# Two-layer hybrid network forward pass with weights streamed through four slots

A Trainium2 kernel in raw Bass, and a series of changes to it. Each change is traced through the code, then its result is given.

The kernel keeps the activations in SBUF and streams weight units through four slots. For each unit, SP loads `raw[r]`, Activation copies it to `whi[r]` in the float32r type, Pool subtracts to give the remainder `wlo[r]`, and PE multiplies with both parts. Per-slot semaphores order this ring: `loaded` for the load, `hi_done` for the copy, `lo_done` for the subtract and `w_used` for PE's release, and Activation runs `AHEAD` units in front of PE. Vector instructions and, apart from the copies in `split_hi`, Activation's compute instructions go through `Chained`, which makes each wait for the one before it, while PSUM banks carry `full` and `free` counters. The program is built twice, so that the first build records how much each counter grows per loop trip and the second turns waits inside loops into expressions of the loop register.

## The inputs

The reference program's inputs, by name, type and shape:

~~~text
x: float32 [1, 512, 1024]
ffn1_norm: float32 [2, 1024]
ffn1_w_gate: float32 [2, 1024, 2816]
ffn1_w_up: float32 [2, 1024, 2816]
ffn1_w_down: float32 [2, 2816, 1024]
mix_norm: float32 [2, 1024]
w_in: float32 [2, 1024, 3328]
gmlp_v_norm: float32 [2, 256]
gmlp_w_s: float32 [2, 4, 128, 128]
gmlp_b_s: float32 [2, 4, 128]
conv_w: float32 [2, 3, 256]
ret_gn: float32 [2, 512]
w_out: float32 [2, 1024, 1024]
ffn2_norm: float32 [2, 1024]
ffn2_w_gate: float32 [2, 1024, 2816]
ffn2_w_up: float32 [2, 1024, 2816]
ffn2_w_down: float32 [2, 2816, 1024]
final_norm: float32 [1024]
mem_2: float32 [1, 256, 1024]
positions_2: int32 [1, 512]
ev_norm_2: float32 [1, 1024]
ev_w_in_2: float32 [1, 1024, 928]
ev_pool_w_2: float32 [1, 4, 128, 128]
ev_pool_scale_2: float32 [1, 512]
ev_q_norm_2: float32 [1, 256]
ev_w_q_up_2: float32 [1, 256, 768]
ev_kv_norm_2: float32 [1, 128]
ev_w_kv_up_2: float32 [1, 128, 1024]
ev_w_out_2: float32 [1, 1024, 1024]
od_norm_2: float32 [1, 1024]
od_w_in_2: float32 [1, 1024, 2048]
od_conv_w_2: float32 [1, 4, 1024]
od_conv_b_2: float32 [1, 1024]
od_w_rgate_2: float32 [1, 4, 256, 256]
od_b_rgate_2: float32 [1, 1024]
od_w_igate_2: float32 [1, 4, 256, 256]
od_b_igate_2: float32 [1, 1024]
od_lambda_2: float32 [1, 1024]
od_w_out_2: float32 [1, 1024, 1024]
xa_norm_x_2: float32 [2, 1024]
xa_norm_mem_2: float32 [2, 1024]
xa_w_q_2: float32 [2, 1024, 1024]
xa_w_kv_2: float32 [2, 1024, 2048]
xa_w_o_2: float32 [2, 1024, 1024]
ffn_norm_2: float32 [2, 1024]
ffn_w_gate_up_2: float32 [2, 1024, 5632]
ffn_w_down_2: float32 [2, 2816, 1024]
final_norm_2: float32 [1024]
~~~

## The kernel

This version passes the check below. Parts that the changes do not touch are left out, as marked.

~~~python
from contextlib import ExitStack, contextmanager
import numpy as np
import concourse.bass as bass
from concourse import mybir
F32 = mybir.dt.float32
F32R = mybir.dt.float32r
I32 = mybir.dt.int32
ALU = mybir.AluOpType
ACT = mybir.ActivationFunctionType
AX = mybir.AxisListType
ENG = mybir.EngineType
P = 128
SEQ = 512
D = 1024
KD = D // P
NB = SEQ // P
D_FF = 2816
KF = D_FF // P
DEPTH = 2
EPS = 1e-6
UNIT = KD * P
SLOTS = 4
AHEAD = 2
MEM = 256
NEG = -1e30
C_HEADS = 4
MLA_HEADS = 8
NOPE = 64
ROPE = 32
QK = NOPE + ROPE
XH = 4
LRU_HEADS = 4
LRU_C = 8.0
def column_plan():
    layer = {}
    at = 0
    for name, n in (("ffn1", 8), ("mix", 8), ("ffn2", 8), ("next", 8), ("vnorm", 2), ("conv", 6), ("gn", 4)):
        layer[name] = at
        at += n
    layer["all"] = at
    rest = {}
    at = 0
    for name, n in (("first", 8), ("final1", 8), ("ev", 8), ("qn", 2), ("kvn", 1), ("pool", 4), ("od", 8),
                    ("cw", 32), ("cb", 8), ("br", 8), ("bi", 8), ("lam", 8), ("xax", 16), ("xam", 16),
                    ("ffn", 16), ("final2", 8), ("freq", 1), ("phase", 1), ("sign", 1)):
        rest[name] = at
        at += n
    rest["all"] = at
    return layer, rest
LCOL, RCOL = column_plan()
class Counter:
    def __init__(self, prog, name, handle=None):
        self.prog, self.name, self.h, self.n = prog, name, handle, 0
    def inc(self, ins, by=1):
        ins.then_inc(self.h, by)
        self.n += by
        for chain in self.prog.chains:
            if chain.open is ins:
                chain.open, chain.last = None, {self.name}
        return ins
    def value(self, plus=0, div=1):
        v = (self.n + plus) // div
        for reg, adds in self.prog.frames:
            s = adds.get(self.name, 0)
            assert s % div == 0
            if s:
                v = reg * (s // div) + v
        return v
    def wait(self, eng):
        v = self.value()
        if not isinstance(v, int) or v > 0:
            eng.wait_ge(self.h, v)
class Chained:
    def __init__(self, prog, eng, name):
        self.prog, self.eng, self.name = prog, eng, name
        self.open, self.last = None, set()
        self.wait_ge = eng.wait_ge
        self.dma_start = eng.dma_start
    def issue(self, op, args, kw):
        self.close()
        for name in sorted(self.last):
            self.prog.sem(name).wait(self.eng)
        self.open = op(*args, **kw)
        return self.open
    def close(self):
        if self.open is not None:
            self.prog.sem(self.name + "_chain").inc(self.open)
    def activation(self, *a, **k):
        return self.issue(self.eng.activation, a, k)
    def tensor_tensor(self, *a, **k):
        return self.issue(self.eng.tensor_tensor, a, k)
    def tensor_scalar(self, *a, **k):
        return self.issue(self.eng.tensor_scalar, a, k)
    def scalar_tensor_tensor(self, *a, **k):
        return self.issue(self.eng.scalar_tensor_tensor, a, k)
    def tensor_tensor_scan(self, *a, **k):
        return self.issue(self.eng.tensor_tensor_scan, a, k)
    def tensor_copy(self, *a, **k):
        return self.issue(self.eng.tensor_copy, a, k)
    def tensor_reduce(self, *a, **k):
        return self.issue(self.eng.tensor_reduce, a, k)
    def reduce_max(self, *a, **k):
        return self.issue(self.eng.reduce_max, a, k)
    def reciprocal(self, *a, **k):
        return self.issue(self.eng.reciprocal, a, k)
    def memset(self, *a, **k):
        return self.issue(self.eng.memset, a, k)
class Bank:
    def __init__(self, prog, n):
        self.t = prog.keep(prog.nc.psum_tensor(f"bank{n}", [P, 512], F32))
        self.full = prog.sem(f"bank{n}_full")
        self.free = prog.sem(f"bank{n}_free")
class Program:
    def __init__(self, nc, ctx, strides):
        self.nc, self.ctx = nc, ctx
        self.strides, self.counters, self.frames, self.loops = strides, {}, [], 0
        self.chains = []
    def chained(self, eng, name):
        self.chains.append(Chained(self, eng, name))
        return self.chains[-1]
    def keep(self, cm):
        return self.ctx.enter_context(cm)
    def sem(self, name):
        if name not in self.counters:
            self.counters[name] = Counter(self, name, self.keep(self.nc.semaphore(name)))
        return self.counters[name]
    @contextmanager
    def loop(self, n):
        adds = self.strides.setdefault(self.loops, {})
        self.loops += 1
        for chain in self.chains:
            chain.close()
            chain.last |= adds.get(chain.name, set())
        before = {k: c.n for k, c in self.counters.items()}
        with self.nc.Fori(0, n, engines=(ENG.PE, ENG.Activation, ENG.DVE)) as i:
            self.frames.append((i, dict(adds)))
            yield i
            for chain in self.chains:
                chain.close()
                adds[chain.name] = set(chain.last)
            self.frames.pop()
        for k, c in self.counters.items():
            start = before.get(k, 0)
            adds[k] = c.n - start
            c.n = start + n * adds[k]
def build(nc, T, strides, turns):
    with ExitStack() as ctx:
        g = Program(nc, ctx, strides)
        pe, sp, pool = nc.tensor, nc.sync, nc.gpsimd
        act, dve = g.chained(nc.scalar, "act"), g.chained(nc.vector, "dve")
        sem = g.sem
        def sb(name, cols, dt=F32, stack=ctx):
            return stack.enter_context(nc.sbuf_tensor(name, [P, cols], dt))
        x = sb("x", KD * SEQ)
        gxh, gxl = sb("gxh", KD * SEQ, F32R), sb("gxl", KD * SEQ, F32R)
        raw = [sb(f"raw{r}", UNIT) for r in range(SLOTS)]
        whi = [sb(f"whi{r}", UNIT, F32R) for r in range(SLOTS)]
        wlo = [sb(f"wlo{r}", UNIT, F32R) for r in range(SLOTS)]
        R = sb("R", SEQ)
        acc = sb("acc", SEQ)
        sq, xs, sd = sb("sq", SEQ), sb("xs", SEQ), sb("sd", SEQ)
        ones, ident = sb("ones", P), sb("ident", P)
        lcol, rcol = sb("lcol", LCOL["all"]), sb("rcol", RCOL["all"])
        banks = [Bank(g, n) for n in range(8)]
        ring = [0]
        def next_bank():
            ring[0] += 1
            return banks[(ring[0] - 1) % 4]
        def rc(name, j=0, n=1):
            return rcol[:, RCOL[name] + j:RCOL[name] + j + n]
        def lc(name, j=0, n=1):
            return lcol[:, LCOL[name] + j:LCOL[name] + j + n]
        def seq(t, k, n=SEQ):
            return t[:, k * n:(k + 1) * n]
        def dyn(t, k, n=SEQ):
            return t[:, bass.ds(k * n, n)]
        def need(eng, *names):
            for n in names:
                sem(n).wait(eng)
        units = g.counters["units"] = Counter(g, "units")
        loaded = [g.keep(nc.semaphore(f"loaded{r}")) for r in range(SLOTS)]
        hi_done = [g.keep(nc.semaphore(f"hi_done{r}")) for r in range(SLOTS)]
        lo_done = [g.keep(nc.semaphore(f"lo_done{r}")) for r in range(SLOTS)]
        w_used = [g.keep(nc.semaphore(f"w_used{r}")) for r in range(SLOTS)]
        def emit_stream():
            with nc.Fori(0, turns, engines=(ENG.SP,)) as q:
                for r in range(SLOTS):
                    sp.wait_ge(lo_done[r], q)
                    sp.dma_start(raw[r][:, :], T["stream"][q * SLOTS + r]).then_inc(loaded[r], 16)
            with nc.Fori(0, turns, engines=(ENG.Pool,)) as q:
                for r in range(SLOTS):
                    pool.wait_ge(hi_done[r], q + 1)
                    pool.tensor_tensor(wlo[r][:, :], raw[r][:, :], whi[r][:, :].bitcast(F32),
                                       ALU.subtract).then_inc(lo_done[r], 1)
        def split_hi(ahead):
            r, q = (units.n + ahead) % SLOTS, units.value(ahead, SLOTS)
            act.wait_ge(loaded[r], q * 16 + 16)
            if not isinstance(q, int) or q > 0:
                act.wait_ge(w_used[r], q)
            nc.scalar.activation(whi[r][:, :], raw[r][:, :], ACT.Copy).then_inc(hi_done[r], 1)
        def open_unit(lo=True):
            split_hi(AHEAD)
            r, q = units.n % SLOTS, units.value(0, SLOTS)
            pe.wait_ge(hi_done[r], q + 1)
            if lo:
                pe.wait_ge(lo_done[r], q + 1)
            return r, q
        def close_unit(r, q, last):
            last.then_inc(w_used[r], 1)
            units.n += 1
            return lambda eng: eng.wait_ge(w_used[r], q + 1)
        def skip_unit():
            r, q = open_unit()
            pe.sem_inc(w_used[r], 1)
            units.n += 1
        def unit_into(out, pairs, first=True, last=True):
            r, q = open_unit(lo=False)
            for k, (h, l) in enumerate(pairs):
                w = seq(whi[r], k, P)
                pe.matmul(out, w, h, start=first and k == 0, stop=False)
                pe.matmul(out, w, l, start=False, stop=False)
            pe.wait_ge(lo_done[r], q + 1)
            for k, (h, l) in enumerate(pairs):
                mm = pe.matmul(out, seq(wlo[r], k, P), h, start=False, stop=last and k == len(pairs) - 1)
            return close_unit(r, q, mm)
        gx = [(seq(gxh, k), seq(gxl, k)) for k in range(KD)]
        def project(pairs=None, n=SEQ):
            b = next_bank()
            b.free.wait(pe)
            return b, unit_into(b.t[:, 0:n], pairs or gx)
        def product3(out, r, cols, h, l, first, last):
            pe.matmul(out, whi[r][:, cols], h, start=first, stop=False)
            pe.matmul(out, whi[r][:, cols], l, start=False, stop=False)
            return pe.matmul(out, wlo[r][:, cols], h, start=False, stop=last)
        def split(src, hi, lo, name):
            sem("hi").inc(dve.tensor_scalar(hi, src, 1.0, None, ALU.mult))
            need(dve, "hi")
            sem(name).inc(dve.tensor_tensor(lo, src, hi.bitcast(F32), ALU.subtract))
        def times(out, a, b, name):
            return sem(name).inc(dve.tensor_tensor(out, a, b, ALU.mult))
        blocks = sb("blocks", P)
        causal = sb("causal", P)
        for t in (ones, blocks, causal):
            sem("fill").inc(pool.memset(t[:, :], 1.0))
        sem("fill").inc(pool.memset(ident[:, :], 0.0))
        need(pool, "fill")
        sem("masks").inc(pool.affine_select(out=ident[:, :], in_=ident[:, :], compare_op=ALU.not_equal,
                                            fill=1.0, base=0, pattern=[[-1, P]], channel_multiplier=1))
        sem("masks").inc(pool.affine_select(out=causal[:, :], in_=causal[:, :], compare_op=ALU.is_ge,
                                            fill=0.0, base=0, pattern=[[1, P]], channel_multiplier=-1))
        sem("zero").inc(dve.memset(sd[:, 0:64], 0.0))
        need(dve, "zero", "fill")
        sem("blocks").inc(dve.tensor_copy(blocks[0:64, 64:P], sd[0:64, 0:64]))
        sem("blocks").inc(dve.tensor_copy(blocks[64:P, 0:64], sd[64:P, 0:64]))
        sem("x_load").inc(sp.dma_start(rcol[:, :], T["rcols"]), 16)
        sem("x_load").inc(sp.dma_start(x[:, :].rearrange("p (k t) -> p k t", k=KD),
                                       T["xT"].rearrange("(k p) t -> p k t", p=P)), 16)
        need(pe, "masks", "blocks")
        need(dve, "masks", "blocks")
        for u in range(AHEAD):
            split_hi(u)
        def new_tile(m, gains, col, wait_xs):
            gain = gains[:, bass.ds(m + col, 1)]
            wait_xs(act)
            need(act, "acc")
            sem("sq").inc(act.activation(sq[:, :], xs[:, :], ACT.Square))
            wait_xs(dve)
            sem("gxh").inc(dve.tensor_scalar(dyn(gxh, m), xs[:, :], gain, None, ALU.mult))
            sem("x").inc(dve.tensor_scalar(dyn(x, m), xs[:, :], 1.0, None, ALU.mult))
            need(dve, "gxh")
            sem("gx").inc(dve.scalar_tensor_tensor(dyn(gxl, m), xs[:, :], gain, dyn(gxh, m).bitcast(F32),
                                                   ALU.mult, ALU.subtract))
            need(dve, "sq", "acc")
            sem("acc").inc(dve.tensor_tensor(acc[:, :], acc[:, :], sq[:, :], ALU.add))
        def clear_acc():
            banks[7].full.wait(dve)
            need(dve, "lcol")
            sem("acc").inc(dve.memset(acc[:, :], 0.0))
        def rstd(dst, squares, ready, width, n=SEQ):
            b = banks[7]
            b.free.wait(pe)
            need(pe, ready)
            b.full.inc(pe.matmul(b.t[:, 0:n], ones[:, :], squares, start=True, stop=True))
            b.full.wait(act)
            need(act, "rstd")
            b.free.inc(act.activation(sd[:, 0:n], b.t[:, 0:n], ACT.Sqrt, bias=EPS, scale=1.0 / width))
            b.free.wait(dve)
            sem("rstd").inc(dve.reciprocal(dst, sd[:, 0:n]))
        def norm_x():
            rstd(R[:, :], acc[:, :], "acc", D)
        def need_norm():
            need(pe, "gx")
            need(dve, "rstd")
        def residual(pairs, ready, scale, gains, col):
            per = -(-len(pairs) // KD)
            clear_acc()
            with g.loop(2) as i:
                need(pe, ready)
                for mm in range(4):
                    b = next_bank()
                    b.free.wait(pe)
                    for u in range(per):
                        done = unit_into(b.t[:, :], pairs[u * KD:(u + 1) * KD], u == 0, u == per - 1)
                    m = i * 4 + mm
                    done(dve)
                    need(dve, "sq", "x")
                    b.free.inc(dve.scalar_tensor_tensor(xs[:, :], b.t[:, :], scale, dyn(x, m),
                                                        ALU.mult, ALU.add))
                    new_tile(m, gains, col, b.free.wait)
            norm_x()
        def rescale(col, gains, next_col):
            clear_acc()
            with g.loop(KD) as m:
                need(dve, "sq", "x", "rstd")
                sem("xs").inc(dve.scalar_tensor_tensor(xs[:, :], dyn(x, m), rcol[:, bass.ds(m + col, 1)],
                                                       R[:, :], ALU.mult, ALU.mult))
                new_tile(m, gains, next_col, sem("xs").wait)
        def ffn(tag, scale, gains, col):
            with ExitStack() as st:
                hh, hl = sb(f"hh{tag}", KF * SEQ, F32R, st), sb(f"hl{tag}", KF * SEQ, F32R, st)
                a, s, u = (sb(f"{n}{tag}", SEQ, F32, st) for n in ("ff_a", "ff_s", "ff_u"))
                with g.loop(KF // 2) as i:
                    need_norm()
                    for mm in range(2):
                        m = i * 2 + mm
                        bg, gate = project()
                        bu, up = project()
                        gate(dve)
                        need(dve, "silu")
                        bg.free.inc(dve.tensor_tensor(a[:, :], bg.t[:, :], R[:, :], ALU.mult))
                        bg.free.wait(act)
                        need(act, "hidden")
                        sem("silu").inc(act.activation(s[:, :], a[:, :], ACT.Silu))
                        up(dve)
                        bu.free.inc(dve.tensor_tensor(u[:, :], bu.t[:, :], R[:, :], ALU.mult))
                        bu.free.wait(dve)
                        need(dve, "silu")
                        times(u[:, :], u[:, :], s[:, :], "ff_t")
                        need(dve, "ff_t")
                        split(u[:, :], dyn(hh, m), dyn(hl, m), "hidden")
                residual([(seq(hh, k), seq(hl, k)) for k in range(KF)], "hidden", scale, gains, col)
        def evac(b, done, out, scale, name=None):
            done(dve)
            n = out.shape[-1]
            return b.free.inc(dve.tensor_tensor(out, b.t[:, 0:n], scale, ALU.mult))
        def mixer1(layer):
            with ExitStack() as st:
                def m(name, cols, dt=F32):
                    return sb("m1_" + name, cols, dt, st)
                yh, yl = m("yh", KD * SEQ, F32R), m("yl", KD * SEQ, F32R)
                ct, sn, dk = m("cos", SEQ), m("sin", SEQ), m("decay", C_HEADS * SEQ)
                ws, bs = m("ws", 4 * P), m("bs", 2 * P)
                kr, qr, t1, vT, vtok = (m(n, SEQ) for n in ("kr", "qr", "t1", "vT", "vtok"))
                sm = m("sm", 10 * P)
                ret, sg = m("ret", C_HEADS * SEQ), m("sg", C_HEADS * SEQ)
                ga, gs = m("ga", SEQ), m("gs", SEQ)
                u, vg, vtg = m("u", 2 * SEQ), m("vg", 2 * SEQ), m("vtg", 2 * SEQ)
                z, cg = m("z", SEQ + 2), m("cg", SEQ)
                need(act, "gx")
                for t, src in ((ct, T["cos"]), (sn, T["sin"]), (dk, T["decay"]), (ws, T["ws"][layer]),
                               (bs, T["bs"][layer])):
                    sem("tables").inc(act.dma_start(t[:, :], src), 16)
                need(dve, "tables", "rstd")
                times(ct[:, :], ct[:, :], R[:, :], "rot")
                times(sn[:, :], sn[:, :], R[:, :], "rot")
                for j in range(4):
                    times(seq(ws, j, P), seq(ws, j, P), causal[:, :], "ws")
                sem("z0").inc(dve.memset(z[:, 0:2], 0.0))
                def rotate(b, done, out):
                    done(dve)
                    banks[7].full.wait(dve)
                    sem("rope").wait(dve)
                    dve.tensor_tensor(out[:, :], b.t[:, :], ct[:, :], ALU.mult)
                    dve.tensor_tensor(t1[0:64, :], b.t[64:P, :], sn[64:P, :], ALU.mult)
                    b.free.inc(dve.tensor_tensor(t1[64:P, :], b.t[0:64, :], sn[0:64, :], ALU.mult))
                    b.free.wait(dve)
                    sem("rope").inc(dve.tensor_tensor(out[:, :], out[:, :], t1[:, :], ALU.add))
                lens = [SEQ - P * i for i in range(NB)]
                offs = [sum(lens[:i]) for i in range(NB)]
                with g.loop(C_HEADS) as h:
                    need_norm()
                    need(dve, "rot")
                    bv, v_done = project()
                    need(dve, "vT")
                    evac(bv, v_done, vT[:, :], R[:, :])
                    bk, k_done = project()
                    rotate(bk, k_done, kr)
# ... lines 388 to 428 left out
                def centre(b, src, ready, ones_, width):
                    b.free.wait(pe)
                    need(pe, ready)
                    b.full.inc(pe.matmul(b.t[:, :], ones_[:, :], src, start=True, stop=True))
                    b.full.wait(dve)
                    b.free.inc(dve.scalar_tensor_tensor(src, b.t[:, :], -1.0 / width, src, ALU.mult, ALU.add))
                def squares(b, src, out):
                    b.free.wait(act)
                    sem("csq").inc(act.activation(out, src, ACT.Square))
                def variance(b, src, out, ones_, width):
                    need(pe, "csq")
                    b.free.wait(pe)
                    b.full.inc(pe.matmul(b.t[:, :], ones_[:, :], src, start=True, stop=True))
                    b.full.wait(act)
                    b.free.inc(act.activation(out, b.t[:, :], ACT.Sqrt, bias=EPS, scale=1.0 / width))
                    b.free.wait(dve)
                    sem("inv").inc(dve.reciprocal(out, out))
# ... lines 446 to 472 left out
                def conv(j):
# ... lines 474 to 483 left out
                    for i in (1, 2):
                        need(dve, "cv")
                        sem("cv").inc(dve.scalar_tensor_tensor(cg[:, :], z[:, i:i + SEQ], lc("conv", 2 * i + j),
                                                               cg[:, :], ALU.mult, ALU.add))
                    b, done = project()
                    need(dve, "cv")
# ... lines 490 to 516 left out
                for j in range(2):
# ... lines 518 to 529 left out
                    b.free.inc(dve.tensor_tensor(ga[:, :].rearrange("p (n t) -> p n t", n=NB),
                                                 b.t[:, :].rearrange("p (n t) -> p n t", n=NB), bias, ALU.add))
                    b.free.wait(dve)
                    times(ga[:, :], ga[:, :], seq(u, j), "gm")
# ... lines 534 to 554 left out
        def mixer2():
            with ExitStack() as st:
                def m(name, cols, dt=F32, stack=st):
                    return sb("m2_" + name, cols, dt, stack)
                yh, yl = m("yh", KD * SEQ, F32R), m("yl", KD * SEQ, F32R)
                Q, K, V = m("Q", MLA_HEADS * SEQ), m("K", MLA_HEADS * SEQ), m("V", NB * SEQ)
                tmp = m("tmp", SEQ)
                with ExitStack() as sa:
# ... lines 563 to 573 left out
                    rows = slice(64, P)
                    f = lambda name: rcol[rows, RCOL[name]:RCOL[name] + 1]
                    TWO_PI = 2 * np.pi
                    p1 = float(np.float32(6.28125))
# ... lines 578 to 581 left out
                    def step(ins):
                        sem("rt").inc(ins)
                        need(dve, "rt")
                    need(dve, "pos")
                    step(dve.tensor_copy(tr, pos[rows, :]))
                    step(dve.tensor_scalar(tr, tr, f("freq"), None, ALU.mult))
                    step(dve.tensor_scalar(tk, tr, 1.0 / TWO_PI, 12582912.0, ALU.mult, ALU.add))
                    step(dve.tensor_scalar(tk, tk, -12582912.0, None, ALU.add))
                    for part in (p1, p2, p3):
                        step(dve.scalar_tensor_tensor(tr, tk, -part, tr, ALU.mult, ALU.add))
                    step(dve.tensor_scalar(tr, tr, f("phase"), None, ALU.add))
                    step(dve.tensor_scalar(tk, tr, float(np.pi), -TWO_PI, ALU.is_gt, ALU.mult))
                    step(dve.tensor_tensor(tr, tr, tk, ALU.add))
                    step(dve.tensor_scalar(tr, tr, 3.141592, -3.141592, ALU.min, ALU.max))
                    need(act, "rt")
# ... lines 597 to 599 left out
                    def rotate2(ps, out, extra=None):
                        sem("rt").inc(dve.tensor_tensor(out, ps[64:96, :], rt[64:96, :], ALU.mult))
                        ins = dve.tensor_tensor(tmp[64:96, :], ps[96:P, :], rt[96:P, :], ALU.mult)
                        return ins
# ... lines 604 to 610 left out
                    step(rotate2(rk, rk[64:96, :]))
                    step(dve.tensor_tensor(rk[64:96, :], rk[64:96, :], tmp[64:96, :], ALU.add))
                    need(act, "rt")
                    Kr = K[64:96, :].rearrange("p (h t) -> p h t", h=MLA_HEADS)
# ... lines 615 to 620 left out
                    need(dve, "csq")
                    sem("cadd").inc(dve.tensor_tensor(ub[1][:, 0:SEQ], ub[1][:, 0:SEQ], ub[2][:, 0:SEQ], ALU.add))
                    need(dve, "kr")
                    rstd(rk[:, :], ub[0][:, 0:SEQ], "csq", P)
# ... lines 625 to 639 left out
                    for j in range(4):
# ... lines 641 to 646 left out
                        for lev in range(j + 1):
                            dst = ub[1 + lev % 2]
                            lo = 2 * n - 1
                            sem("win").inc(dve.tensor_tensor(dst[:, lo:], src[:, lo:], src[:, lo - n:SEQ + 16 - n], ALU.add))
                            need(dve, "win")
                            src, n = dst, 2 * n
# ... lines 653 to 670 left out
                    for j, b in enumerate(bs_):
                        b.free.inc(dve.tensor_scalar(tmp[:, :], b.t[:, :], rc("pool", j), None, ALU.mult))
                        b.free.wait(dve)
                        split(tmp[:, :], seq(yh, j), seq(yl, j), "y")
                    need(pe, "latent")
                    for half in range(2):
                        r, q = open_unit()
                        for e in range(4):
# ... lines 679 to 698 left out
                            b.free.inc(dve.tensor_tensor(Q[64:96, h * SEQ:(h + 1) * SEQ],
                                                         Q[64:96, h * SEQ:(h + 1) * SEQ], tmp[64:96, :], ALU.add))
                    r, q = open_unit()
                    for h in range(MLA_HEADS):
# ... lines 703 to 708 left out
                    for i in range(NB):
# ... lines 710 to 712 left out
                        for w, cc in ((whi, ch), (wlo, ch), (whi, cl)):
                            mm = pe.matmul(b.t[:, :], cc[2][:, ts], w[r][:, 4 * P:8 * P],
                                           start=w is whi and cc is ch, stop=cc is cl)
                        if i < NB - 1:
                            b.full.inc(mm)
# ... lines 718 to 724 left out
                with ExitStack() as sa:
# ... lines 726 to 735 left out
                    tp.full.wait(dve)
                    tp.free.inc(dve.tensor_scalar(off[:, :], tp.t[:, 0:P], -1.0, -NEG, ALU.add, ALU.mult))
                    tp.free.wait(dve)
                    V3 = V[:, :].rearrange("p (b c) -> p b c", b=NB)
# ... lines 740 to 742 left out
                    with g.loop(MLA_HEADS // 2) as i2:
                        for e in range(2):
# ... lines 745 to 755 left out
                            for i in range(NB):
                                b = banks[i]
                                n = (i + 1) * P
                                b.full.wait(dve)
                                sem("mask").inc(dve.tensor_tensor(b.t[:, i * P:n], b.t[:, i * P:n], off[:, :], ALU.add))
                                need(dve, "mask", "exp")
                                sem("mx").inc(dve.reduce_max(mx[:, i:i + 1], b.t[:, 0:n], AX.X))
# ... lines 763 to 799 left out
        def memory_attention(tag, layer, ffn_col):
            with ExitStack() as st:
                def m(name, cols, dt=F32):
                    return sb(f"xa{tag}_{name}", cols, dt, st)
# ... lines 804 to 817 left out
                with g.loop(KD) as k:
# ... lines 819 to 823 left out
                    sem("mgx").inc(dve.scalar_tensor_tensor(dyn(ml, k, MEM), tile, gain, dyn(mh, k, MEM).bitcast(F32),
                                                            ALU.mult, ALU.subtract))
                    sem("macc").inc(dve.tensor_tensor(acc[:, 0:MEM], acc[:, 0:MEM], mt[:, :], ALU.add))
                mp = [(seq(mh, k, MEM), seq(ml, k, MEM)) for k in range(KD)]
                rm_done = [False]
                sb4, sb5, tb6, tb7 = banks[4:8]
                def head_tiles():
# ... lines 831 to 835 left out
                    need(pe, "mgx")
                    if not rm_done[0]:
                        rm_done[0] = True
                        rstd(Rm[:, :], acc[:, 0:MEM], "macc", D, MEM)
# ... lines 840 to 919 left out
        def mixer3():
            with ExitStack() as st:
                def m(name, cols, dt=F32):
                    return sb("m3_" + name, cols, dt, st)
# ... lines 924 to 932 left out
                def step(ins):
                    sem("st").inc(ins)
                    need(dve, "st")
# ... lines 936 to 941 left out
                need(dve, "ex")
                step(dve.tensor_scalar(w, e, 2.0, None, ALU.add))
                step(dve.reciprocal(w, w))
                step(dve.tensor_tensor(w, w, e, ALU.mult))
                step(dve.tensor_tensor(e, w, w, ALU.mult))
                step(dve.tensor_scalar(hc[:, :], e, 1.0 / 17, None, ALU.mult))
                for n in (15, 13, 11, 9, 7, 5, 3):
                    step(dve.tensor_scalar(hc[:, :], hc[:, :], 1.0 / n, None, ALU.add))
                    step(dve.tensor_tensor(hc[:, :], hc[:, :], e, ALU.mult))
                step(dve.tensor_scalar(hc[:, :], hc[:, :], 1.0, None, ALU.add))
                step(dve.tensor_tensor(w, w, hc[:, :], ALU.mult))
                step(dve.scalar_tensor_tensor(sp8[:, :], w, 2.0, sp8[:, :], ALU.mult, ALU.add))
                step(dve.tensor_scalar(sp8[:, :], sp8[:, :], LRU_C, None, ALU.mult))
                need(dve, "pos")
                step(dve.tensor_copy(keep[:, :], pos[:, :]))
                step(dve.tensor_scalar(keep[:, :], keep[:, :], 0.0, None, ALU.not_equal))
                step(dve.tensor_scalar(begin[:, :], keep[:, :], -1.0, 1.0, ALU.mult, ALU.add))
                step(dve.memset(xp[:, 0:4], 0.0))
                def head(h):
# ... lines 961 to 965 left out
                    for j in range(2):
# ... lines 967 to 970 left out
                        c = seq(xc, j)
                        col = lambda name, k: rcol[:, bass.ds(h * 2 + (RCOL[name] + k + j), 1)]
                        sem("cv").inc(dve.tensor_scalar(c, xp[:, 1:1 + SEQ], col("cw", 0), col("cb", 0), ALU.mult, ALU.add))
                        for k in (1, 2, 3):
                            need(dve, "cv")
                            sem("cv").inc(dve.scalar_tensor_tensor(c, xp[:, 1 + k:1 + k + SEQ], col("cw", 8 * k), c,
                                                                   ALU.mult, ALU.add))
                        need(dve, "cv")
                        split(c, seq(xh, j), seq(xl, j), "xs3")
# ... lines 980 to 998 left out
                    for j in range(2):
# ... lines 1000 to 1005 left out
                        need(dve, "u")
                        step(dve.tensor_scalar(t[:, :], uu[:, :], 1.0, None, ALU.add))
                        step(dve.reciprocal(t[:, :], t[:, :]))
                        step(dve.scalar_tensor_tensor(uu[:, :], uu[:, :], 0.0, t[:, :], ALU.max, ALU.mult))
# ... lines 1010 to 1015 left out
                        step(dve.tensor_tensor(uu[:, :], uu[:, :], keep[:, :], ALU.mult))
                        step(dve.tensor_tensor(uu[:, :], uu[:, :], begin[:, :], ALU.add))
                        step(dve.tensor_tensor(uu[:, :], uu[:, :], ii[:, :], ALU.mult))
                        step(dve.tensor_tensor_scan(t[:, :], aa[:, :], uu[:, :], 0.0, ALU.mult, ALU.add))
                        need(dve, "gelu")
                        sem("scan").inc(dve.tensor_tensor(t[:, :], t[:, :], seq(gt, j), ALU.mult))
# ... lines 1022 to 1035 left out
        ffn("4", 1.0, rcol, RCOL["final2"])
        for u in range(AHEAD, SLOTS):
            split_hi(u)
        emit_stream()
# ... lines 1040 to 1046 left out
        need(act, "out")
        return units.n
def m_tiles(w):
    k, m = w.shape
    return w.reshape(k // P, P, m // P, P).transpose(2, 1, 0, 3).reshape(m // P, P, k)
def tail_units(w):
    pad = -(-KF // KD) * UNIT - w.shape[0]
    t = m_tiles(np.concatenate([w, np.zeros((pad, w.shape[1]), w.dtype)]))
    return t.reshape(KD, P, -1, UNIT).transpose(0, 2, 1, 3).reshape(-1, P, UNIT)
def stream(i):
    def pairs(a, b):
        return np.stack([m_tiles(a), m_tiles(b)], 1).reshape(-1, P, UNIT)
# ... lines 1059 to 1081 left out
    def xa(l):
        q = m_tiles(i["xa_w_q_2"][l])
        kv = m_tiles(i["xa_w_kv_2"][l])
        per = [[q[2 * h:2 * h + 2], kv[2 * h:2 * h + 2], kv[8 + 2 * h:10 + 2 * h]] for h in range(XH)]
        return [t for p in per for t in p] + [m_tiles(i["xa_w_o_2"][l])]
    def ffn(l):
        w = i["ffn_w_gate_up_2"][l]
        return [pairs(w[:, 0:D_FF], w[:, D_FF:]), tail_units(i["ffn_w_down_2"][l])]
# ... lines 1090 to 1101 left out
def columns(v):
    return np.ascontiguousarray(v.reshape(-1, P).T)
def tables():
# ... lines 1105 to 1115 left out
    invcnt = np.tile((1.0 / cnt).reshape(1, -1), (P, 1)).astype(np.float32)
    f = (10000.0 ** (-np.arange(16) / 16)).astype(np.float32)
    freq = np.tile(f, 8).reshape(P, 1)
# ... lines 1119 to 1123 left out
def kernel(**inputs):
# ... lines 1125 to 1146 left out
    def program(strides):
        nc = bacc.Bacc("TRN2", target_bir_lowering=False, num_devices=1)
        T = {k: nc.dram_tensor(k, a.shape, mybir.dt.from_np(a.dtype), kind="ExternalInput").ap()
             for k, a in arrays.items()}
        T["outT"] = nc.dram_tensor("outT", (D, SEQ), F32, kind="ExternalOutput").ap()
        used = build(nc, T, strides, n // SLOTS)
        assert used + SLOTS == n, (used, n)
        return nc
    strides = {}
    program(strides)
    nc = program(strides)
    r = run(nc, [arrays], core_ids=[0])
    return np.ascontiguousarray(r.results[0]["outT"].T)[None]
~~~

## The check

Each version is built for the chip and then run in the instruction-level simulator with its race detector on. The run must end, and the outputs must be finite and agree with the reference within bounds. A version can fail by a data race (a PSUM bank conflict among them), a semaphore race, a deadlock, NaN or inf, wrong values, a read of memory that it has not written, or a refusal by the build. The simulator fills memory that was never written with NaN and refuses most reads of bytes that still belong to an earlier tile.

## Change 1, to the kernel above

~~~diff
--- before.py
+++ after.py
@@ -68,6 +68,8 @@
         return v
     def wait(self, eng):
         v = self.value()
+        if not isinstance(v, int) and self.n == 0:
+            self.prog.begun_at_one.add(self.name)
         if not isinstance(v, int) or v > 0:
             eng.wait_ge(self.h, v)
 class Chained:
@@ -115,6 +117,10 @@
         self.nc, self.ctx = nc, ctx
         self.strides, self.counters, self.frames, self.loops = strides, {}, [], 0
         self.chains = []
+        self.begun_at_one = strides.setdefault("begun_at_one", set())
+        for name in sorted(self.begun_at_one):
+            nc.gpsimd.sem_inc(self.sem(name).h, 1)
+            self.counters[name].n = 1
     def chained(self, eng, name):
         self.chains.append(Chained(self, eng, name))
         return self.chains[-1]
@@ -182,10 +188,13 @@
         hi_done = [g.keep(nc.semaphore(f"hi_done{r}")) for r in range(SLOTS)]
         lo_done = [g.keep(nc.semaphore(f"lo_done{r}")) for r in range(SLOTS)]
         w_used = [g.keep(nc.semaphore(f"w_used{r}")) for r in range(SLOTS)]
+        for r in range(SLOTS):
+            pool.sem_inc(lo_done[r], 1)
+            pool.sem_inc(w_used[r], 1)
         def emit_stream():
             with nc.Fori(0, turns, engines=(ENG.SP,)) as q:
                 for r in range(SLOTS):
-                    sp.wait_ge(lo_done[r], q)
+                    sp.wait_ge(lo_done[r], q + 1)
                     sp.dma_start(raw[r][:, :], T["stream"][q * SLOTS + r]).then_inc(loaded[r], 16)
             with nc.Fori(0, turns, engines=(ENG.Pool,)) as q:
                 for r in range(SLOTS):
@@ -195,20 +204,19 @@
         def split_hi(ahead):
             r, q = (units.n + ahead) % SLOTS, units.value(ahead, SLOTS)
             act.wait_ge(loaded[r], q * 16 + 16)
-            if not isinstance(q, int) or q > 0:
-                act.wait_ge(w_used[r], q)
+            act.wait_ge(w_used[r], q + 1)
             nc.scalar.activation(whi[r][:, :], raw[r][:, :], ACT.Copy).then_inc(hi_done[r], 1)
         def open_unit(lo=True):
             split_hi(AHEAD)
             r, q = units.n % SLOTS, units.value(0, SLOTS)
             pe.wait_ge(hi_done[r], q + 1)
             if lo:
-                pe.wait_ge(lo_done[r], q + 1)
+                pe.wait_ge(lo_done[r], q + 2)
             return r, q
         def close_unit(r, q, last):
             last.then_inc(w_used[r], 1)
             units.n += 1
-            return lambda eng: eng.wait_ge(w_used[r], q + 1)
+            return lambda eng: eng.wait_ge(w_used[r], q + 2)
         def skip_unit():
             r, q = open_unit()
             pe.sem_inc(w_used[r], 1)
@@ -219,7 +227,7 @@
                 w = seq(whi[r], k, P)
                 pe.matmul(out, w, h, start=first and k == 0, stop=False)
                 pe.matmul(out, w, l, start=False, stop=False)
-            pe.wait_ge(lo_done[r], q + 1)
+            pe.wait_ge(lo_done[r], q + 2)
             for k, (h, l) in enumerate(pairs):
                 mm = pe.matmul(out, seq(wlo[r], k, P), h, start=False, stop=last and k == len(pairs) - 1)
             return close_unit(r, q, mm)
~~~

The change has Pool increment `lo_done` and `w_used` once at the start, raises the waits on them by one, and starts at one every counter recorded in `begun_at_one`. Two things are to be checked: whether each wait on `lo_done` and `w_used` still stands for the same completed unit, and whether every counter's `n` matches the increments its semaphore has received when `wait` computes a value.

Pool's `pool.sem_inc(lo_done[r], 1)` and `pool.sem_inc(w_used[r], 1)` wait for nothing, so each count is one plus the units finished in that slot. The subtract of unit `q` lifts `lo_done[r]` to `q + 2`, which both PE waits ask for; SP at turn `q` asks for `q + 1`, the subtract of unit `q - 1`. On `w_used[r]`, `split_hi` asks for `q + 1`, the release of unit `q - 1`, and the function from `close_unit` asks for `q + 2`, the release of unit `q`. PE cannot supply the first count, because its matmuls need `hi_done[r]`, which Activation sends only after `w_used[r]` has reached 1. Each wait keeps its unit.

A name enters `begun_at_one` only when `v` is not an integer, which takes a nonzero stride in `frames`. In the first `program(strides)` every copied `adds` is empty, so the set stays empty. The second build reads it in `Program.__init__`, before its own waits add names, and no build follows. Every `n` starts at zero, like its semaphore.

Verdict: it passes the check.

Result: the version passed the check.

## Change 2, on top of change 1

~~~diff
--- before.py
+++ after.py
@@ -204,7 +204,8 @@
         def split_hi(ahead):
             r, q = (units.n + ahead) % SLOTS, units.value(ahead, SLOTS)
             act.wait_ge(loaded[r], q * 16 + 16)
-            act.wait_ge(w_used[r], q + 1)
+            if not isinstance(q, int) or q > 0:
+                act.wait_ge(w_used[r], q)
             nc.scalar.activation(whi[r][:, :], raw[r][:, :], ACT.Copy).then_inc(hi_done[r], 1)
         def open_unit(lo=True):
             split_hi(AHEAD)
~~~

The change makes `split_hi` wait for `w_used[r]` to reach `q` rather than `q + 1`, and omits the wait when `q` is a plain zero. Two things are to be checked: whether PE has finished reading the slot's previous unit from `whi[r]` before Activation overwrites it, and whether PE has finished reading `wlo[r]` before Pool, released by `hi_done[r]`, overwrites that.

`w_used[r]` starts at 1 from Pool and rises by 1 with PE's release of each unit, so it reaches `q + 1` when unit `q - 1` of the slot is released. In slot 1, unit 5 has `q` = 1, and `act.wait_ge(w_used[r], q)` asks for 1, which Pool's increment alone supplies. The wait for `loaded[1]` at 32 leads back to SP's wait for `lo_done[1]` at 2 and Pool's subtract of unit 1, never to PE. In a trip of `ffn`'s loop, the second `up` splits the unit that reuses the first `up`'s slot, when Activation has waited through `bg.free.wait(act)` only for the first `gate`. If the trip starts at unit 0, Activation can therefore rewrite `whi[1]` while unit 1's `pe.matmul(out, w, l, start=False, stop=False)` still reads it. Leaving out the wait at a plain zero is harmless, as no earlier unit exists.

Pool waits only for `hi_done[r]`, so `wlo[r]` is exposed too. That second fault comes later, because Pool starts after Activation's copy. The race on `whi[r]` is met first.

Verdict: it fails with a data race.

Result: the version failed with a data race.

~~~text
RaceCondition: Single-core race (core 0)
WRITE(whi1) without proper synchronization with prior op READ(whi1) which is PE instruction #27, but this WRITE is only synchronized with PE instructions through #25.
Prior Instruction I-248 :  PE Matmult out=[dt.float32@bank1_set:[[512, 128], [1, 512]]] in=[dt.float32r@gxl_set:[[4096, 128], [1, 512]], dt.float32r@whi1_set:[[1024, 128], [1, 128]]] start_tensor_calc=False stop_tensor_calc=False tile_size=(128, 128) tile_position=(0, 0) 
Current Instruction I-404 : ACT Activation wait:S[w_used1]>=R[Activation_tmp_366] out=[dt.float32r@whi1_set:[[1024, 128], [1, 1024]]] in=[dt.float32@raw1_set:[[1024, 128], [1, 1024]], 0, 1, 0] func=ActivationFunctionType.Copy  update:S[hi_done1]++1
~~~

## Change 3, on top of change 1

~~~diff
--- before.py
+++ after.py
@@ -211,7 +211,7 @@
             r, q = units.n % SLOTS, units.value(0, SLOTS)
             pe.wait_ge(hi_done[r], q + 1)
             if lo:
-                pe.wait_ge(lo_done[r], q + 2)
+                pe.wait_ge(lo_done[r], q + 1)
             return r, q
         def close_unit(r, q, last):
             last.then_inc(w_used[r], 1)
~~~

The change lowers the value of `lo_done[r]` that PE awaits in `open_unit` from `q + 2` to `q + 1`. Two things are to be checked: whether `skip_unit` releases `w_used[r]` only when the slot's `whi[r]` may be overwritten, and whether Pool has finished writing the current unit's `wlo[r]` before the matmuls that follow `open_unit()`, such as those in `product3`, read it.

`skip_unit` runs `open_unit()` and then `pe.sem_inc(w_used[r], 1)`, with no matmul on the unit. The other reader of `whi[r]` is Pool's subtract. Activation's next copy into the slot also waits for the next load in `loaded[r]`, and SP issues that load only when `lo_done[r]` reaches `q + 2`, which is the end of unit `q`'s subtract. Pool has then read `whi[r]`, so the first place holds.

Pool's initial `sem_inc` makes `lo_done[r]` one plus the finished subtracts. After unit `q - 1` it stands at `q + 1`, and only the subtract of unit `q` brings `q + 2`. `open_unit` now asks for `q + 1`, which is already true, and `hi_done[r]` at `q + 1` is the same event that lets Pool begin writing `wlo[r]`. `unit_into` keeps its own wait for `q + 2`, but `product3` has none. Its `return pe.matmul(out, wlo[r][:, cols], h, start=False, stop=last)` can read `wlo[r]` while Pool is still writing it, or before, when it holds the slot's previous remainder. That read races with Pool's write.

Verdict: it fails with a data race.

Result: the version failed with a data race.

~~~text
RaceCondition: Single-core race (core 0)
READ(wlo0) without proper synchronization with prior op WRITE(wlo0) which is Pool instruction #453, but this READ is only synchronized with Pool instructions through #451.
Prior Instruction I-12353 :  PL TensorTensor wait:S[hi_done0]>=R[Pool_tmp_12350] out=[dt.float32r@wlo0_set:[[1024, 128], [1, 1024]]] in=[dt.float32@raw0_set:[[1024, 128], [1, 1024]], dt.float32@whi0_set:[[1024, 128], [1, 1024]]] op=AluOpType.subtract  update:S[lo_done0]++1
Current Instruction I-4799 :  PE Matmult out=[dt.float32@bank2_set:[[512, 128], [1, 512]]] in=[dt.float32r@m2_yh_set:[[4096, 128], [1, 512]], dt.float32r@wlo0_set:[[1024, 128], [1, 128]]] start_tensor_calc=False stop_tensor_calc=True tile_size=(128, 128) tile_position=(0, 0) 
~~~
